# Two-layer FFN, RG-LRU and gated delta-rule trunk with state outputs

A Trainium2 kernel in Tile, and a series of changes to it. Each change is traced through the code, then its result is given.

For each of two layers the kernel runs a feed-forward phase, a mixer (RG-LRU recurrence and gated delta rule) and a second feed-forward phase over 320 tokens, 256 from the prompt and 64 from eight samples. Each projection is cut into `Unit`s of 3 × `nk` matmuls over high and low float32r splits, and a `Fill` object places these matmuls on TensorE between the mixer's own small matmuls. `boundary` applies the post-norm, adds the residual, splits the new `x` and writes `rsb2`, the reciprocal RMS that later `done` callbacks multiply in. PSUM is divided into three `mm`, four `sm` and one `st` bank; SBUF tiles come from tagged pools, many with a single slot. Tile derives all waits from the tile accesses, while TensorE instructions keep the order in which the code writes them.

## The inputs

The reference program's inputs, by name, type and shape:

~~~text
x_prompt: float32 [1, 256, 1024]
x_sample: float32 [8, 8, 1024]
state_conv: float32 [2, 8, 3, 2048]
state_rglru: float32 [2, 8, 512]
state_delta: float32 [2, 8, 4, 128, 128]
ffn1_norm_pre: float32 [2, 1024]
ffn1_w_up: float32 [2, 1024, 5632]
ffn1_w_down: float32 [2, 2816, 1024]
ffn1_norm_post: float32 [2, 1024]
mix_norm_pre: float32 [2, 1024]
w_in: float32 [2, 1024, 3080]
conv_w: float32 [2, 4, 2048]
conv_b_rg: float32 [2, 512]
rg_w_a: float32 [2, 8, 64, 64]
rg_b_a: float32 [2, 512]
rg_w_x: float32 [2, 8, 64, 64]
rg_b_x: float32 [2, 512]
rg_lambda: float32 [2, 512]
dn_a_log: float32 [2, 4]
dn_dt_bias: float32 [2, 4]
dn_norm_w: float32 [2, 128]
w_out: float32 [2, 1024, 1024]
mix_norm_post: float32 [2, 1024]
ffn2_norm_pre: float32 [2, 1024]
ffn2_w_up: float32 [2, 1024, 5632]
ffn2_w_down: float32 [2, 2816, 1024]
ffn2_norm_post: float32 [2, 1024]
final_norm: float32 [1024]
~~~

## The kernel

This version passes the check below. Parts that the changes do not touch are left out, as marked.

~~~python
from contextlib import ExitStack
import concourse.bass as bass
import concourse.tile as tile
from concourse import mybir
from concourse._compat import with_exitstack
from concourse.masks import make_identity
F32 = mybir.dt.float32
F32R = mybir.dt.float32r
I32 = mybir.dt.int32
AF = mybir.ActivationFunctionType
OP = mybir.AluOpType
PSUM = bass.MemoryType.PSUM
D = 1024
KD = 8
NP = 256
NB = 8
SL = 8
T = NP + NB * SL
DEPTH = 2
DFF = 2816
KF = 22
NH = 4
CCH = 2048
EPS = 1e-6
PADW = 3 + NP + NB * (3 + SL)
CVW = PADW - 3
NU = 10
HPO = 400
HPW = 0
HPB = 60
WX = 5
FS = 40
AP = 0
MP = 5
FP = 4
FK = [8, 8, 8, 8]
AQ = 0
SO = 0
ZM = 0
TK = 0
CM = (1, 1, 1)
HPX = 400
HPS = 200
HPQ = 0
XA = 4
SN = 3
PF = 1
WD = 10
WE = 20
XE = 4
PW = [1]
WT = [3, 3, 3, 7, 7]
PS = [(0, 1, 2), (0, 2, 1), (0, 2, 1)]
PO = [0, 0, -1, 0, 1, 1, -1, 2, 2, -1, 2, 1, -1]
XC = []
FL = [6, 37, 32, 9, 15, 8, 0, 14, 0, 11, 10, 4, 0, 11, 5, 0, 11, 12, 14, 6, 0, 11, 16]
FZ = [11, 11, 11, 22, 8, 17]
FY = [10, 10, 5, 3, 11, 6]
def bc(ap, n):
    return ap.to_broadcast([ap.shape[0], n])
def il(ap):
    return ap.rearrange("p (a b) -> p b a", a=2)
def hv(ap):
    return ap.rearrange("p (a b) -> p a b", a=2)
def pr(ap):
    return ap.rearrange("p (b a) -> p a b", a=2)
@with_exitstack
def trunk(ctx, tc, x_prompt, x_sample, state_conv, state_rglru, state_delta,
          ffn1_norm_pre, ffn1_w_up, ffn1_w_down, ffn1_norm_post,
          mix_norm_pre, w_in, conv_w, conv_b_rg, rg_w_a, rg_b_a, rg_w_x, rg_b_x,
          rg_lambda, dn_a_log, dn_dt_bias, dn_norm_w, w_out, mix_norm_post,
          ffn2_norm_pre, ffn2_w_up, ffn2_w_down, ffn2_norm_post, final_norm,
          y_prompt, y_sample, conv_p, rg_p, dn_p, conv_s, rg_s, dn_s):
    nc = tc.nc
    act, dve, pe, pool = nc.scalar.activation, nc.vector, nc.tensor, nc.gpsimd
    stt = dve.scalar_tensor_tensor
    ctx.enter_context(tc.manual_schedule(engines={mybir.EngineType.PE}))
    consts = ctx.enter_context(tc.tile_pool(name="consts", bufs=1))
    wts = ctx.enter_context(tc.tile_pool(name="wts", bufs=3))
    aux = ctx.enter_context(tc.tile_pool(name="aux", bufs=2))
    mmp = ctx.enter_context(tc.tile_pool(name="mmp", bufs=3, space=PSUM))
    smp = ctx.enter_context(tc.tile_pool(name="smp", bufs=4, space=PSUM))
    stp = ctx.enter_context(tc.tile_pool(name="stp", bufs=1, space=PSUM))
    tmp = ctx.enter_context(tc.tile_pool(name="tmp", bufs=2))
    HF = [slice(0, 64), slice(64, 128)]
    TOK = ((0, 128), (128, 256), (192, 320))
    C = {}
    rows = {}
    def mmtile():
        return mmp.tile([128, 512], F32, name="mm")
    def smtile():
        return smp.tile([128, 512], F32, name="sm")
    cnt = [0]
    def ptile():
        cnt[0] += 1
        return mmtile() if cnt[0] % 7 < 3 else smtile()
    def sttile():
        return stp.tile([128, 512], F32, name="st")
    def wload(src, r0, nk, c0, spare=False, sub=None, tok=None):
        raw = wts.tile([128, 8, 128], F32, name="raw", bufs=5)
        nc.sync.dma_start(raw[:, :nk], src[r0:r0 + nk * 128, c0:c0 + 128].rearrange("(k p) c -> p k c", p=128))
        if spare:
            w = aux.tile([128, 16, 128], F32R, name="aux")
            wh, wl = w[:, 0:8], w[:, 8:16]
        else:
            wh = wts.tile([128, 8, 128], F32R, name="wh")
            wl = wts.tile([128, 8, 128], F32R, name="wl")
# ... lines 108 to 116 left out
        def __init__(self, alloc, rows=128):
            self.alloc, self.rows, self.t = alloc, rows, None
        def ps(self):
            if self.t is None:
                self.t = self.alloc()
            return self.t[0:self.rows, 0:T]
    class Unit:
        def __init__(self, load, blk, xs, nk=8, k0=0, first=True, last=True, done=None, order=None):
            self.load, self.blk, self.xs, self.nk, self.k0 = load, blk, xs, nk, k0
            self.first, self.last, self.done, self.w, self.pos = first, last, done, None, 0
            self.seq = [(k, q) for k in order or range(nk) for q in range(3)]
# ... lines 128 to 134 left out
    class Fill:
        def __init__(self, units, spare=()):
            self.u, self.i, self.spare = units, 0, spare
        def prefetch(self, upto):
            for i, u in enumerate(self.u[:upto]):
                if u.w is None:
                    u.w = u.load(i in self.spare)
        def __call__(self, n):
            while n > 0 and self.i < len(self.u):
                u = self.u[self.i]
                self.prefetch(self.i + 3)
                u.mm()
                n -= 1
                if u.pos == 3 * u.nk:
                    self.i += 1
                    if u.done:
                        u.done(u.blk.t)
        def to(self, i):
            while self.i < min(i, len(self.u)):
                self(1)
        def inter(self, n, steps):
            us = self.u[self.i:self.i + n]
            self.prefetch(self.i + n)
            for _ in range(steps):
                for u in us:
                    u.mm()
                    u.mm()
                for u in us:
                    u.mm()
        def warm(self, n):
            u = self.u[0]
            for _ in range(n):
                pe.matmul(u.blk.ps(), u.w[0][:, 0, :], il(u.xs(False, 7)), start=True, stop=True)
        def inter_done(self, n, start=0):
            for u in self.u[start:n]:
                if u.done:
                    u.done(u.blk.t)
    ident = consts.tile([128, 128], F32, name="ident")
    ones = consts.tile([128, 128], F32, name="ones")
    eps_t = consts.tile([128, 1], F32, name="eps_t")
    x = consts.tile([128, KD, T], F32, name="x")
    hp = consts.tile([128, KD, T], F32, name="hp")
    xh = consts.tile([128, KD, T], F32R, name="xh")
    xl = consts.tile([128, KD, T], F32R, name="xl")
    acc = consts.tile([128, T], F32, name="acc")
    rsb2 = consts.tile([128, T], F32, name="rsb2")
    def xsplit(lo, k):
        return (xl if lo else xh)[:, k, :]
    def sqrt_table():
        act(tmp.tile([128, 1], F32, name="r2"), acc[:, 0:1], AF.Sqrt)
    def sqtile():
        return tmp.tile([128, T], F32, name="sq", bufs=3)
    def split_x(k, g):
        h = hv(xh[:, k])
        act(h, pr(x[:, k]), AF.Copy, scale=g)
        stt(hv(xl[:, k]), pr(x[:, k]), g, h.bitcast(F32), op0=OP.mult, op1=OP.subtract)
    def sumsq_mm(ps, s, start, stop):
        for t, (a, b) in enumerate(TOK):
            pe.matmul(ps[:, t:t + 1], s[:, a:b], ones[:, 0:1], start=start and t == 0, stop=stop,
                      skip_group_check=True)
    def rstd(ps, eps=None):
        rs = tmp.tile([128, 3], F32, name="rs")
        act(rs, ps[:, 0:3], AF.Sqrt, scale=1.0 / D, bias=eps_t if eps is None else eps)
        dve.reciprocal(rs, rs)
        return rs
    def rowbc(rs):
        rb = smtile()
        for t, (a, b) in enumerate(TOK):
            pe.transpose(rb[:, a:b], bc(rs[:, t:t + 1], 128), ident)
        return rb
    sq_first = {}
    def accum(i, n, s, eng=None):
        eng = eng or dve
        if i == 0:
            sq_first[0] = s
        elif i == 1:
            eng.tensor_add(acc, sq_first[0], s)
        elif i < n - 1:
            eng.tensor_add(acc, acc, s)
    def softplus(out, y, shape, scale_t):
        n = [0]
        def t():
            n[0] += 1
            return tmp.tile([128, 16], F32, name=f"sp{n[0]}")[:, 0:shape]
        ay, e, z, z2, p = t(), t(), t(), t(), t()
        stt(ay, y, -1.0, y, op0=OP.mult, op1=OP.max)
        act(e, ay, AF.Exp, scale=-1.0)
        dve.tensor_scalar(z, e, 2.0, None, op0=OP.add)
        dve.reciprocal(z, z)
        dve.tensor_mul(z, z, e)
        dve.tensor_mul(z2, z, z)
        dve.tensor_scalar(p, z2, 1.0 / 17, None, op0=OP.mult)
        for c in (15, 13, 11, 9, 7, 5, 3):
            stt(p, p, 1.0 / c, z2, op0=OP.add, op1=OP.mult)
        stt(p, p, 1.0, z, op0=OP.add, op1=OP.mult)
        dve.tensor_scalar(ay, y, 0.0, None, op0=OP.max)
        stt(p, p, 2.0, ay, op0=OP.mult, op1=OP.add)
        dve.tensor_mul(out, p, scale_t)
    LEV = (1, 2, 4, 8, 16, 32)
    mT, mN = {}, {}
    def vcol(nm, i):
        return C["vec"][:, 0, rows[nm] + i:rows[nm] + i + 1]
    def build_consts(sg):
        vr = sg.tile([128, 3, 128], F32, name="vr")
# ... lines 239 to 252 left out
        one = sg.tile([128, 128], F32, name="one")
        dve.tensor_scalar(one, rsb2[:, :128], 0.0, 1.0, op0=OP.min, op1=OP.max)
        U = C["U"] = consts.tile([128, 128], F32, name="U")
        pool.affine_select(out=U, in_=one, pattern=[[1, 128]], compare_op=OP.is_ge, fill=0.0, base=0,
                           channel_multiplier=-1)
        mnP = C["mnP"] = consts.tile([128, 128], F32, name="mnP")
        dve.tensor_scalar(mnP, U, 1.0, 1e30, op0=OP.subtract, op1=OP.mult)
        Lt = sg.tile([128, 128], F32, name="Lt")
        dve.tensor_scalar(Lt, U, -1.0, 1.0, op0=OP.mult, op1=OP.add)
        Us = sg.tile([128, 128], F32, name="Us")
        dve.tensor_sub(Us, U, ident)
        same8 = C["same8"] = consts.tile([128, 128], F32, name="same8")
        Bp = ident
        for s in LEV:
            s2 = 2 * s
            if s2 == 8:
                B = same8
            else:
                B = sg.tile([128, 128], F32, name="B", bufs=3)
# ... lines 272 to 278 left out
            d = sg.tile([128, 128], F32, name="Bd", bufs=2)
            dve.tensor_sub(d, B, Bp)
            if s == 1:
                mN[s] = consts.tile([128, 64], I32, name=f"mN{s}")
            else:
                mT[s] = consts.tile([128, 64], I32, name=f"mT{s}")
# ... lines 285 to 290 left out
        U8 = C["U8"] = consts.tile([128, 128], F32, name="U8")
        dve.tensor_mul(U8, U, same8)
        mn8 = C["mn8"] = consts.tile([128, 64], F32, name="mn8")
        identc = C["identc"] = consts.tile([128, 64], F32, name="identc")
        sel4 = C["sel4"] = consts.tile([128, 4], F32, name="sel4")
# ... lines 296 to 298 left out
        sel16 = C["sel16"] = consts.tile([128, 16], F32, name="sel16")
# ... lines 300 to 303 left out
        nal = C["nal"] = consts.tile([128, 2, NU], F32, name="nal")
        dtb = C["dtb"] = consts.tile([128, 2, NU], F32, name="dtb")
        sm0 = sg.tile([128, 2, 2, 4], F32, name="sm0")
# ... lines 307 to 317 left out
        mhalf = C["mhalf"] = consts.tile([128, NU], F32, name="mhalf")
        dve.memset(mhalf, -0.5)
        def late():
            vec = C["vec"] = consts.tile([128, 3, 128], F32, name="vec")
# ... lines 322 to 325 left out
            half_post = C["half_post"] = consts.tile([128, 4, 8], F32, name="half_post")
            for i, nm in enumerate(("f1post", "f2post")):
                act(half_post[:, 2 * i:2 * i + 2],
                    vec[:, 0, rows[nm]:rows[nm] + 16].rearrange("p (l k) -> p l k", l=2), AF.Copy, scale=0.5)
            hcw = C["hcw"] = consts.tile([128, 128], F32, name="hcw")
            dve.tensor_scalar(hcw, vec[:, 1], 0.5, None, op0=OP.mult)
# ... lines 332 to 335 left out
            nsp8 = C["nsp8"] = consts.tile([128, 8], F32, name="nsp8")
            sp8 = C["sp8"] = consts.tile([128, 8], F32, name="sp8")
            ln_ = sg.tile([128, 8], F32, name="ln_")
            dve.tensor_scalar(ln_, vec[:, 0, rows["lam"]:rows["lam"] + 8], -1.0, None, op0=OP.mult)
            m8 = sg.tile([128, 8], F32, name="m8")
            dve.memset(m8, -4.0)
            softplus(nsp8, ln_, 8, m8)
            dve.tensor_scalar(sp8, nsp8, -1.0, None, op0=OP.mult)
        return late
    def boundary(slast, gname, l, F, n, side):
        side = list(side) + [None] * 3
        cnt[0] = -1
        if side[0]:
            side[0]()
        st = sttile()
        sumsq_mm(st, acc, True, False)
        sumsq_mm(st, slast, False, True)
        if side[1]:
            side[1]()
        with tc.high_priority(offset=HPB):
            rs = rstd(st)
        rb = rowbc(rs)
        if side[2]:
            side[2]()
        F.warm(12)
        st2 = sttile()
        for k in range(KD):
            if k != 1:
                t = tmp.tile([128, T], F32, name="bt")
            with tc.high_priority(offset=HPB):
                dve.tensor_mul(t, hp[:, k], rb[:, :T])
                dve.tensor_add(x[:, k], x[:, k], t)
                split_x(k, vcol(gname, 8 * l + k))
            s = sqtile()
            act(s, x[:, k], AF.Square)
            accum(k, KD, s, pool if AP else dve)
            F.inter(n, 1)
        F.i = n
        F(8)
        sumsq_mm(st2, acc, True, False)
        sumsq_mm(st2, s, False, True)
        with tc.high_priority(offset=HPB):
            rs = rstd(st2)
        F(10)
        rb2 = rowbc(rs)
        act(rsb2, rb2[:, :T], AF.Copy)
    def xtoken():
        z = tmp.tile([128, 1], F32, name="tk", bufs=6)
        dve.tensor_scalar(z, x[:, WX, 0:1], 0.0, 0.0, op0=OP.max, op1=OP.min)
        return z
    def outblock(m, ps, col, nat=True):
        s = sqtile()
        if nat:
            v, s_, h_ = ps[:, :T], s, hp[:, m]
        else:
            v, s_, h_ = pr(ps[:, :T]), hv(s), hv(hp[:, m])
        act(s_, v, AF.Square)
        act(h_, v, AF.Copy, scale=col)
        accum(m, KD, s)
        return s
    class Ffn:
        def __init__(self, l, w_up, w_down, postcol, last=False, pre=FP):
# ... lines 398 to 400 left out
            self.fp = self.ex.enter_context(tc.tile_pool(name="ffn", bufs=2))
            self.gh = self.fp.tile([128, KF, T], F32R, name="gh", bufs=1)
            self.gl = self.fp.tile([128, KF, T], F32R, name="gl", bufs=1)
            def gsplit(lo, k):
                return (self.gl if lo else self.gh)[:, k, :]
            units = []
            self.pg = {}
            self.slast = None
            for j in range(KF):
                for c in range(2):
                    units.append(Unit(lambda a, j=j, c=c: wload(w_up[l], 0, 8, c * DFF + j * 128, a,
                                                                          *self.st0(2 * j + c)), Blk(ptile), xsplit,
                                      done=lambda ps, j=j, c=c: self.up_done(j, c, ps)))
# ... lines 414 to 422 left out
        def st0(self, i):
            if self.pre:
                return (dve, (False, xtoken)) if i == 4 else ()
            if i >= len(WT):
                return ()
            def tok():
                z = tmp.tile([128, 1], F32, name="tk", bufs=6)
                with tc.high_priority(offset=HPX):
                    dve.tensor_scalar(z, x[:, WT[i], 0:1], 0.0, 0.0, op0=OP.max, op1=OP.min)
                return z
            return (pool if i in PW else dve), (i == 0, tok)
        def up_done(self, j, c, ps):
            if c == 0:
                self.pg[j] = ps
                return
            t1 = self.fp.tile([128, T], F32, name="t1")
            t2 = self.fp.tile([128, T], F32, name="t2")
            dve.tensor_mul(t1, self.pg[j][:, :T], rsb2)
            act(t1, t1, AF.Silu)
            dve.tensor_mul(t2, ps[:, :T], rsb2)
            dve.tensor_mul(t2, t2, t1)
            h = hv(self.gh[:, j])
            act(h, pr(t2), AF.Copy)
            dve.tensor_sub(hv(self.gl[:, j]), pr(t2), h.bitcast(F32))
        def down_done(self, m, ps):
            if self.last:
                self.tail_block(m, ps)
            else:
                self.slast = outblock(m, ps, self.postcol(m))
        def run(self, mids=()):
            F = self.F
            F.inter_done(self.n)
            for i, f in mids:
                F.to(i)
                f()
            F.to(2 * KF + 12)
            sqrt_table()
            F.to(len(F.u))
            self.ex.close()
            return self.slast
        def run_last(self):
            F = self.F
            F.inter_done(self.n)
            fin = self.fp
            self.gfb = fin.tile([128, D], F32, name="gfb", bufs=1)
            nc.gpsimd.dma_start(self.gfb, bass.AP(tensor=final_norm.tensor, offset=final_norm.offset,
                                                  ap=[[0, 128], [1, D]]))
            xT = (aux.tile([128, 2, D], F32, name="aux"), fin.tile([128, 1, D], F32, name="xT2", bufs=1))
            hT = (fin.tile([128, 2, D], F32, name="hT", bufs=1), fin.tile([128, 1, D], F32, name="hT2", bufs=1))
            for m in range(KD):
                F.to(2 * KF + 3 * m)
                F(18)
                self.xpose(x[:, m], xT, m)
                if m:
                    self.xpose(self.hm, hT, m - 1)
                if m == KD - 1:
                    st = sttile()
                    sumsq_mm(st, acc, True, False)
                    sqrt_table()
            F.to(len(F.u))
            sumsq_mm(st, self.slast, False, True)
            self.xpose(self.hm, hT, KD - 1)
            rs = rstd(st)
            ss = tmp.tile([128, 3], F32, name="rs")
            gfb = self.gfb
            xT = (xT[0][:, 0], xT[0][:, 1], xT[1][:, 0])
            hT = (hT[0][:, 0], hT[0][:, 1], hT[1][:, 0])
            yg = hp.rearrange("p k t -> p (k t)")[:, :D]
            r2a = sqtile()
            r2s = [r2a[:, t:t + 1] for t in range(3)]
            for t in range(3):
                stt(xT[t], hT[t], rs[:, t:t + 1], xT[t], op0=OP.mult, op1=OP.add)
                act(hT[t], xT[t], AF.Square, accum_out=ss[:, t:t + 1])
                if t == 1:
                    nc.gpsimd.tensor_mul(yg, xT[t], gfb)
                act(r2s[t], ss[:, t:t + 1], AF.Sqrt, scale=1.0 / D, bias=eps_t)
            for t in (0, 1, 2):
                dve.reciprocal(r2s[t], r2s[t])
                if t == 1:
                    act(xT[t], yg, AF.Copy, scale=r2s[t])
                else:
                    stt(xT[t], xT[t], r2s[t], gfb, op0=OP.mult, op1=OP.mult)
                if t < 2:
                    (nc.sync, nc.scalar)[t].dma_start(y_prompt[0, 128 * t:128 * t + 128], xT[t])
                else:
                    nc.sync.dma_start(y_sample.rearrange("b s d -> (b s) d"), xT[t][64:128])
            self.ex.close()
        def xpose(self, src, dst, m):
            ps = ptile()
            for t, (a, b) in enumerate(TOK):
                pe.transpose(ps[:, t * 128:(t + 1) * 128], src[:, a:b], ident)
            for i, (a, b) in enumerate(((0, 256), (256, 384))):
                act(dst[i][:, :, m * 128:(m + 1) * 128], ps[:, a:b].rearrange("p (t c) -> p t c", c=128), AF.Copy)
        def tail_block(self, m, ps):
            s = sqtile()
            act(s, ps[:, :T], AF.Square)
            self.hm = tmp.tile([128, T], F32, name="bt")
            act(self.hm, ps[:, :T], AF.Copy, scale=self.postcol(m))
            accum(m, KD, s)
            self.slast = s
    def rowtile():
        return consts.tile([27, 512], F32, name="row", bufs=2)
    def state_prep(l):
        stT = consts.tile([128, 16, 24], F32, name="stT")
        rows_ = {}
        def load(qs):
            for q in qs:
                rows_[q] = rowtile()[0:24]
                nc.gpsimd.dma_start(rows_[q], state_conv[l].rearrange("b j c -> (b j) c")[:, q * 512:(q + 1) * 512])
        def xp(qs):
            for q in qs:
                sp = smtile()
                for c in range(4):
                    pe.transpose(sp[:, c * 24:(c + 1) * 24], rows_[q][:, c * 128:(c + 1) * 128], ident[0:24, 0:24])
                act(stT[:, 4 * q:4 * q + 4].rearrange("p a b -> p (a b)"), sp[:, 0:96], AF.Copy)
        def first():
            xp((2, 1))
            load((3, 0))
        return lambda: load((2, 1)), stT, first, lambda: xp((3, 0))
    class Mixer:
        def __init__(self, l, side):
            self.l, self.stT, self.late_state = l, side[1], side[3]
            self.ex = ExitStack()
            self.mp = self.ex.enter_context(tc.tile_pool(name="mix", bufs=1))
            wsr = tmp.tile([128, 8, 8], F32, name="wsr", bufs=1)
            wsh = tmp.tile([128, 8, 8], F32R, name="wsh", bufs=1)
            wsl = tmp.tile([128, 8, 8], F32R, name="wsl", bufs=1)
# ... lines 550 to 570 left out
            self.nct = consts.tile([128, 16, 27], F32, name="nct")
            self.rgl = consts.tile([128, 4, 9], F32, name="rgl")
# ... lines 573 to 578 left out
        def mt(self, shape, name, bufs=1, dt=F32):
            return self.mp.tile(shape, dt, name=name, bufs=bufs)
        def ptok(self, name):
            t = self.mt([128, NH * T], name)
            return t[:, 0:NH * NP].rearrange("p (h i) -> p h i", h=NH), \
                t[:, NH * NP:].rearrange("p (h i) -> p h i", h=NH)
# ... lines 585 to 587 left out
            def cwc(w):
                i = (l * 4 + w) * 16 + ct
                return C["hcw"][:, i:i + 1] if tanh else vec[:, 1, i:i + 1]
# ... lines 591 to 629 left out
        def scal_done(self, ps):
            sc8 = self.sc8 = self.mt([8, 512], "PY", 2)
            dve.tensor_mul(sc8[:, 0:320], ps[0:8, :T], rsb2[0:8])
            dve.tensor_mul(sc8[:, 320:384], ps[0:8, 256:320], rsb2[0:8, 256:320])
        def k_done(self, h, ps):
            self.conv(8 + h, ps, self.ka[:, h], self.kas[:, h])
        def q_done(self, h, ps):
            self.conv(4 + h, ps, self.qa[:, h], self.qas[:, h])
        def v_done(self, h, ps):
            self.conv(12 + h, ps, self.va[:, h], self.vas[:, h])
        def rg_done(self, c, ps):
            self.conv(c, ps, self.xr[:, c, 0:NP], self.xr[:, c, NP:T])
        def token(self, a):
            t = self.mt([128, 1], "tok", 2)
            dve.tensor_scalar(t, a, 0.0, 0.0, op0=OP.max, op1=OP.min)
            return t
        def gate_done(self, c, ps):
            assert self.scanned
            t = tmp.tile([128, T], F32, name="bt")
            dve.tensor_mul(t, ps[:, :T], rsb2)
            act(t, t, AF.Gelu_apprx_tanh, bias=self.tok)
            dve.tensor_mul(self.xr[:, c], self.xr[:, c], t)
        def z_done(self, h, ps):
            if h == 0:
                self.zz = self.mt([128, 4, T], "ka")
            dve.tensor_mul(self.zz[:, h], ps[:, :T], rsb2)
        def run(self):
# ... lines 657 to 662 left out
            def flat(a):
                return a.rearrange("p u c -> p (u c)")
# ... lines 665 to 672 left out
            L = mt([128, 2, NU], "L")
# ... lines 674 to 684 left out
            def sumsq_units(c0, src, srcs, hs):
                for h in hs:
# ... lines 687 to 692 left out
                    else:
                        sx = tmp.tile([128, NH, 64], F32, name="sqs")
# ... lines 695 to 708 left out
            G = mt([128, 52], "G")
            GE = mt([128, 62], "GE")
# ... lines 711 to 752 left out
            def tok(u0, src, srcs, dst, scl, sums=None):
# ... lines 754 to 766 left out
                for i in range(n):
                    u = u0 + i
                    act(dst[:, u], ps[:, i * 128:(i + 1) * 128], AF.Copy, scale=scl[:, u:u + 1])
            def tok_v(u0):
                tok(u0, va, vas, vn, nk)
            F(FL[4])
# ... lines 773 to 802 left out
            def Aq(u, h):
                return nA[HF[h], u, HF[h]] if u < 8 else nAs[HF[h], u - 8]
            def mb(m, n):
                return m.unsqueeze(1).to_broadcast([m.shape[0], n, 64])
            def quads(us, lhs, rhs):
                ps = smtile()
                for i, u in enumerate(us):
                    for h in range(2):
                        pe.matmul(ps[HF[h], 64 * i:64 * i + 64], lhs(u, h), rhs(u, h), start=True, stop=True)
                return ps[:, 0:64 * len(us)].rearrange("p (u c) -> p u c", c=64)
# ... lines 813 to 839 left out
            def qsum():
                sumsq_units(10, qa, qas, (3, 4))
                dve.tensor_scalar(qss, ssp[:, 10:20], 128.0 * EPS, 128.0 * EPS * EPS, op0=OP.mult, op1=OP.add)
# ... lines 843 to 845 left out
            SS = []
            pool.memset(kz, 0.0)
            def kq_prep():
# ... lines 849 to 853 left out
                for p in range(2):
                    S = aux.tile([128, 2, NB, 128], F32, name="aux")
# ... lines 856 to 875 left out
            def qsq(*hs):
                return lambda: sumsq_units(10, qa, qas, hs)
            def kqs(p, hh):
                return lambda: skq(p, hh)
# ... lines 880 to 882 left out
            for li, s in enumerate(LEV[1:]):
# ... lines 884 to 889 left out
                Y = {}
# ... lines 891 to 899 left out
                for a, b in grp:
                    n = b - a
                    z = quads(range(a, b), lambda u, h: Nt[HF[h], u], lambda u, h: Y[a][HF[h], u - a])
                    with tc.high_priority(offset=HPO):
# ... lines 904 to 906 left out
                        else:
                            for h in range(2):
                                dve.transpose(Nt[64 * h:64 * h + 32, a:b, 32:64], z[64 * h + 32:64 * h + 64, :, 0:32])
            Nf = mt([128, 8, 128], "DN4")
            pool.memset(Nf[64:128, :, 0:64], 0.0)
            act(Nf[0:64, :, 0:64], Nt[0:64, 0:8], AF.Copy)
            act(Nf[64:128, :, 64:128], Nt[64:128, 0:8], AF.Copy)
            F(FZ[5])
            ps = smtile()
            for u in range(8):
                pe.matmul(ps[64:128, 64 * u:64 * u + 64], nA[0:64, u, 64:128], Tt[0:64, u], start=True, stop=True)
            ys = mt([128, 8, 64], "PY", 2)
            act(flat(ys[64:128]), ps[64:128], AF.Copy)
            F(FY[5])
            ps = smtile()
            for u in range(8):
                pe.matmul(ps[0:64, 64 * u:64 * u + 64], ys[64:128, u], Nt[64:128, u], start=True, stop=True)
            act(Nf[0:64, :, 64:128], ps[0:64].rearrange("p (u c) -> p u c", c=64), AF.Copy)
            F.to(13)
            F(FL[9])
            for u0 in (0, 4, 8):
                tok_v(u0)
                F(FL[10])
            oss = mt([128, NU], "oss")
            fs = mt([128, NU], "fs")
            por = mt([128, NU * 128], "qa").rearrange("p (u c) -> p u c", c=128)
            ots = {}
            def scale_o(u0, n):
                for i in range(n):
                    act(sqtile()[:, 0:128], por[:, u0 + i], AF.Square, accum_out=oss[:, u0 + i:u0 + i + 1])
                us = slice(u0, u0 + n)
                stt(fs[:, us], oss[:, us], 1.0 / 128, qss[:, us], op0=OP.mult, op1=OP.add)
                pool.tensor_tensor(fs[:, us], fs[:, us], mhalf[:, us], op=OP.pow)
                for i in range(n):
                    if SO:
                        dve.tensor_scalar(por[:, u0 + i], por[:, u0 + i], fs[:, u0 + i:u0 + i + 1], None, op0=OP.mult)
                    else:
                        act(por[:, u0 + i], por[:, u0 + i], AF.Copy, scale=fs[:, u0 + i:u0 + i + 1])
            def bank4(f):
                ps = smtile()
                for h in range(NH):
                    f(ps[:, h * 128:(h + 1) * 128], h)
                return ps.rearrange("p (h c) -> p h c", h=NH)
            def rg():
                F.to(17)
                F(FL[11])
                rt, it = hp[:, 4:8], hp[:, 0:4]
                for c in range(4):
                    for i, (dst, bn) in enumerate(((rt, "ba"), (it, "bx"))):
                        ps = smtile()
                        pe.matmul(ps[:, :T], self.wbd[:, i, c], xr[:, c], start=True, stop=True)
                        act(dst[:, c], ps[:, :T], AF.Tanh, scale=0.5, bias=vcol(bn, 4 * l + c))
                        F(FL[12])
                aa = mt([128, 4, T], "vo")
                for c in range(4):
                    i8 = 4 * l + c
                    n4, p4 = C["nsp8"][:, i8:i8 + 1], C["sp8"][:, i8:i8 + 1]
                    act(aa[:, c], rt[:, c], AF.Exp, scale=n4, bias=n4)
                    act(rt[:, c], rt[:, c], AF.Tanh, scale=p4, bias=p4)
                for c in range(4):
                    stt(it[:, c], it[:, c], 1.0, xr[:, c], op0=OP.add, op1=OP.mult)
                    a2 = mt([128, T], "a2", 2)
                    if AQ:
                        pool.tensor_mul(a2, aa[:, c], aa[:, c])
                    else:
                        act(a2, aa[:, c], AF.Square)
                    stt(rt[:, c], a2, 1.0, rt[:, c], op0=OP.add, op1=OP.mult)
                for c in range(4):
                    act(rt[:, c], rt[:, c], AF.Sqrt, scale=0.25)
                    dve.tensor_mul(it[:, c], it[:, c], rt[:, c])
                    h0 = vec[:, 2, 32 * l + c:32 * l + 32:4]
                    ts_ = mt([128, NB], "ts_", 2)
                    dve.tensor_mul(ts_, aa[:, c, NP:T:SL], h0)
                    dve.tensor_add(it[:, c, NP:T:SL], it[:, c, NP:T:SL], ts_)
                    pool.memset(aa[:, c, 0:1], 0.0)
                    pool.memset(aa[:, c, NP:T:SL], 0.0)
                    dve.tensor_tensor_scan(xr[:, c], aa[:, c], it[:, c], 0.0, op0=OP.mult, op1=OP.add)
                rgl = self.rgl
                pool.tensor_copy(rgl[:, :, 0:1], xr[:, :, NP - 1:NP])
                pool.tensor_copy(rgl[:, :, 1:9], xr[:, :, NP + SL - 1:T:SL])
                self.scanned = True
            S1 = mt([128, NH, 128], "S1")
            for t in range(2):
                u0 = 4 * t
                if t:
                    rg()
                    ps = bank4(lambda d, h: pe.matmul(d, ka[:, h, 128:256], S1[:, h], start=True, stop=True))
                    with tc.high_priority(offset=HPO):
                        for h in range(NH):
                            stt(vn[:, u0 + h], ps[:, h], negEG[:, u0 + h:u0 + h + 1], vn[:, u0 + h],
                                op0=OP.mult, op1=OP.add)
                    F(FL[13])
                ps = bank4(lambda d, h: pe.matmul(d, Nf[:, u0 + h], vn[:, u0 + h], start=True, stop=True))
                with tc.high_priority(offset=HPO):
                    for h in range(NH):
                        act(vn[:, u0 + h], ps[:, h], AF.Copy, scale=dd[:, u0 + h:u0 + h + 1])
                F(FL[14])
                ps = bank4(lambda d, h: pe.matmul(d, kd[:, u0 + h], vn[:, u0 + h], start=True, stop=True))
                F(FL[15])
                po = smtile()
                for h in range(NH):
                    d = po[:, h * 128:(h + 1) * 128]
                    if t:
                        pe.matmul(d, qg[:, h, 0:128], S1[:, h], start=True, stop=False)
                    pe.matmul(d, at[:, u0 + h], vn[:, u0 + h], start=t == 0, stop=True)
                with tc.high_priority(offset=HPO):
                    if t == 0:
                        dve.tensor_copy(S1, ps)
                    else:
                        for h in range(NH):
                            stt(S1[:, h], S1[:, h], eGL[:, u0 + h:u0 + h + 1], ps[:, h], op0=OP.mult, op1=OP.add)
                act(por[:, u0:u0 + 4], po.rearrange("p (u c) -> p u c", c=128), AF.Copy)
                F(FL[16])
                scale_o(u0, 4)
            nc.gpsimd.dma_start(dn_p[l, 0].rearrange("h d e -> d h e"), S1)
            with tc.high_priority(offset=HPO):
                for p in range(2):
                    u = 8 + p
                    stt(vn[:, u], kso[:, 0, p], negEG[:, u:u + 1], vn[:, u], op0=OP.mult, op1=OP.add)
            F(FL[17])
            ps = smtile()
            for p in range(2):
                u = 8 + p
                for h in range(2):
                    pe.matmul(ps[HF[h], 128 * p:128 * p + 128], Nt[HF[h], u], vn[HF[h], u], start=True, stop=True)
            with tc.high_priority(offset=HPO):
                for p in range(2):
                    u = 8 + p
                    act(vn[:, u], ps[:, 128 * p:128 * p + 128], AF.Copy, scale=dd[:, u:u + 1])
            F(FL[18])
            pso = smtile()
            for p in range(2):
                u = 8 + p
                pe.matmul(pso[:, p * 128:p * 128 + 128], ats[:, p], vn[:, u], start=True, stop=True)
            dve.tensor_add(por[:, 8:10], pso[:, 0:256].rearrange("p (u c) -> p u c", c=128), kso[:, 1])
            scale_o(8, 2)
            ves = []
            for p in range(2):
                ve = mt([128, 4, 128], ("nA", "at")[p])
                pool.tensor_tensor(ve, vn[:, 8 + p].unsqueeze(1).to_broadcast([128, 4, 128]),
                                   sel4.unsqueeze(2).to_broadcast([128, 4, 128]), op=OP.mult)
                ves.append(ve)
            F.to(21)
            zz = self.zz
            if ZM:
                gp = mt([128, 1], "gp")
                act(gp, hp[:, 7, 0:1], AF.Gelu_apprx_tanh)
                self.tok = tok = self.token(gp)
                for h in range(NH):
                    t = tmp.tile([128, T], F32, name="bt")
                    act(t, zz[:, h], AF.Tanh, scale=0.5, bias=tok)
                    stt(zz[:, h], t, 1.0, zz[:, h], op0=OP.add, op1=OP.mult)
            else:
                tok = self.token(hp[:, 7, 0:1])
                for h in range(NH):
                    act(zz[:, h], zz[:, h], AF.Silu, bias=tok)
                self.tok = self.token(zz[:, 3, 0:1])
            mh = {0: mt([128, 4, T], "vo", 1, F32R), 1: None}
            ml = {}
            for p in range(2):
                u = 8 + p
                S = SS[p]
                ve = ves[p]
                F(FL[19])
                ps2 = [smtile() for _ in range(4)]
                for j in range(4):
                    r = slice(32 * j, 32 * j + 32)
                    pe.matmul(ps2[j], kd[r, u], ve[r], start=True, stop=True)
                for j in range(4):
                    sv4 = S[:, j // 2, 4 * (j % 2):4 * (j % 2) + 4].rearrange("p b e -> p (b e)")
                    dve.tensor_add(sv4, sv4, ps2[j])
                for h in range(2):
                    nc.gpsimd.dma_start(dn_s[l][:, 2 * p + h].rearrange("b d e -> d b e"), S[:, h])
            mh[1] = mt([128, 4, T], "kd", 1, F32R)
            ml[1] = mt([128, 4, T], "vn", 1, F32R)
            def finish_o(u0, n, c0, cw):
                pt = smtile()
                for i in range(n):
                    pe.transpose(pt[:, i * 128:(i + 1) * 128], por[:, u0 + i], ident)
                v = zz[:, :, c0:c0 + cw]
                dve.tensor_mul(v, pt[:, 0:n * 128].rearrange("p (h i) -> p h i", h=NH), v)
                dnw = vec[:, 2, 64 + l:65 + l]
                act(mh[1][:, :, c0:c0 + cw], v, AF.Copy, scale=dnw)
                stt(ml[1][:, :, c0:c0 + cw], v, dnw, mh[1][:, :, c0:c0 + cw].bitcast(F32), op0=OP.mult, op1=OP.subtract)
            def split_r(c):
                act(mh[0][:, c], xr[:, c], AF.Copy)
                dve.tensor_sub(ml[0][:, c], xr[:, c], mh[0][:, c].bitcast(F32))
            for t in range(2):
                finish_o(4 * t, 4, 128 * t, 128)
                F(FL[21])
            finish_o(8, 2, NP, 64)
            ml[0] = mt([128, 4, T], "qa", 1, F32R)
            for c in range(4):
                F.to(22 + c)
                split_r(c)
            self.msplit = lambda lo, k: (ml if lo else mh)[k // 4][:, k % 4]
            F.inter(2, 4)
            F.to(31)
            sqrt_table()
            F.to(24 + KD)
            F.to(25 + KD)
            self.ex.close()
            return self.slast
        def out_done(self, m, ps):
            self.slast = outblock(m, ps, vcol("mpost", 8 * self.l + m), False)
        def outputs(self):
            l, rgl, nct = self.l, self.rgl, self.nct
            def rg_out():
                ps = smtile()
                for c in range(4):
                    pe.transpose(ps[0:9, c * 128:(c + 1) * 128], rgl[:, c], ident)
                rgo = rowtile()[0:9]
                act(rgo, ps[0:9], AF.Copy)
                nc.gpsimd.dma_start(rg_p[l], rgo[0:1])
                nc.gpsimd.dma_start(rg_s[l], rgo[1:9])
            def cv(q):
                ps = smtile()
                for c in range(4):
                    pe.transpose(ps[0:27, c * 128:(c + 1) * 128], nct[:, 4 * q + c], ident)
                nco = rowtile()
                act(nco, ps[0:27], AF.Copy)
                nc.gpsimd.dma_start(conv_p[l, 0][:, q * 512:(q + 1) * 512], nco[0:3])
                nc.gpsimd.dma_start(conv_s[l].rearrange("b j c -> (b j) c")[:, q * 512:(q + 1) * 512], nco[3:27])
            def a():
                rg_out()
                cv(0)
            def b():
                cv(1)
                cv(2)
            return [a, b, lambda: cv(3)]
    def ffn1(l, pre=FP):
        return Ffn(l, ffn1_w_up, ffn1_w_down, lambda m: C["half_post"][:, l, m:m + 1], pre=pre)
    def ffn2(l):
        return Ffn(l, ffn2_w_up, ffn2_w_down, lambda m: C["half_post"][:, 2 + l, m:m + 1], last=l == DEPTH - 1)
    ph = ffn1(0, 0)
    vr0 = ph.fp.tile([16, 128], F32, name="vr0", bufs=1)
    nc.scalar.dma_start(vr0, ffn1_norm_pre.rearrange("l (k p) -> (l k) p", p=128))
    xtok = ph.fp.tile([128, 3, D], F32, name="xtok", bufs=1)
# ... lines 1145 to 1150 left out
    act(tmp.tile([128, 1], F32, name="r2"), eps_t, AF.Sqrt)
    dve.tensor_copy(ph.gh[:, 0], bc(ones[:, 0:1], T))
    gp0 = ph.fp.tile([128, 16], F32, name="gp0", bufs=1)
    F = ph.F
    ph.n = n = SN
    cnt[0] = -1
    def dummies(m):
        ps = sttile()
        for _ in range(m):
            pe.matmul(ps[:, :T], ph.gh[:, 0, :128], ph.gh[:, 0], start=True, stop=True)
# ... lines 1161 to 1183 left out
    XB = 4
# ... lines 1185 to 1197 left out
    ss = tmp.tile([128, 3], F32, name="rs")
# ... lines 1199 to 1203 left out
    eps2 = tmp.tile([128, 1], F32, name="r2")
    dve.tensor_scalar(eps2, x[:, XE, 0:1], 0.0, EPS, op0=OP.min, op1=OP.max)
    rs = rstd(ss, eps2)
    rb2 = smtile()
    for t, r in enumerate((128, 128, 64)):
        pe.transpose(rb2[:, t * 128:t * 128 + r], bc(rs[0:r, t:t + 1], 128), ident[0:r, 0:r])
# ... lines 1210 to 1212 left out
    def consts_a():
        late.append(build_consts(sgx.enter_context(tc.tile_pool(name="stg", bufs=1))))
    def consts_b():
        late[0]()
        sgx.close()
    for l in range(DEPTH):
        side = state_prep(l)
        mids = [(14, side[0])]
        if l == 0:
            mids = [(4, consts_a), (10, consts_b)] + mids
        s = ph.run(mids)
        mx = Mixer(l, side)
        boundary(s, "mpre", l, mx.F, mx.n, [None, side[2]])
        s = mx.run()
        ph = ffn2(l)
        boundary(s, "f2pre", l, ph.F, ph.n, mx.outputs())
        if l + 1 < DEPTH:
            nxt_side = None
            s = ph.run()
            ph = ffn1(l + 1)
            boundary(s, "f1pre", l + 1, ph.F, ph.n, [])
        else:
            ph.run_last()
_INS = ['x_prompt', 'x_sample', 'state_conv', 'state_rglru', 'state_delta',
        'ffn1_norm_pre', 'ffn1_w_up', 'ffn1_w_down', 'ffn1_norm_post',
# ... lines 1238 to 1240 left out
_OUTS = [((1, 256, 1024), 'float32'), ((8, 8, 1024), 'float32'), ((2, 1, 3, 2048), 'float32'),
         ((2, 1, 512), 'float32'), ((2, 1, 4, 128, 128), 'float32'), ((2, 8, 3, 2048), 'float32'),
         ((2, 8, 512), 'float32'), ((2, 8, 4, 128, 128), 'float32')]
def kernel(**inputs):
# ... lines 1245 to 1248 left out
    from concourse.bass_utils import run_bass_kernel_spmd as _run
    nc = _bacc.Bacc("TRN2", target_bir_lowering=False, num_devices=1)
    arrays, args = {}, []
    for name in _INS:
        a = _np.ascontiguousarray(inputs[name])
        arrays[f"in_{name}_dram"] = a
        args.append(nc.dram_tensor(f"in_{name}_dram", a.shape, _mybir.dt.from_np(a.dtype), kind="ExternalInput").ap())
    for i, (shape, dtype) in enumerate(_OUTS):
        dt = _mybir.dt.from_np(_np.dtype(dtype))
        args.append(nc.dram_tensor(f"out_{i}_dram", shape, dt, kind="ExternalOutput").ap())
# ... lines 1259 to 1263 left out
~~~

## The check

Each version is built for the chip and then run in the instruction-level simulator with its race detector on. The run must end, and the outputs must be finite and agree with the reference within bounds. A version can fail by a data race (a PSUM bank conflict among them), a semaphore race, a deadlock, NaN or inf, wrong values, a read of memory that it has not written, or a refusal by the build. The simulator fills memory that was never written with NaN and refuses most reads of bytes that still belong to an earlier tile. Tile gives a tile its slot at its first write; tiles of one tag take their slots in the order in which the code first writes them, while other ready work may be reordered; a deadlock over slots is found when the kernel is built.

## Change 1, to the kernel above

~~~diff
--- before.py
+++ after.py
@@ -53,7 +53,7 @@
 PS = [(0, 1, 2), (0, 2, 1), (0, 2, 1)]
 PO = [0, 0, -1, 0, 1, 1, -1, 2, 2, -1, 2, 1, -1]
 XC = []
-FL = [6, 37, 32, 9, 15, 8, 0, 14, 0, 11, 10, 4, 0, 11, 5, 0, 11, 12, 14, 6, 0, 11, 16]
+FL = [14, 37, 32, 9, 15, 8, 0, 14, 0, 11, 10, 4, 0, 11, 5, 0, 11, 12, 14, 6, 0, 11, 16]
 FZ = [11, 11, 11, 22, 8, 17]
 FY = [10, 10, 5, 3, 11, 6]
 def bc(ap, n):
@@ -342,7 +342,7 @@
             softplus(nsp8, ln_, 8, m8)
             dve.tensor_scalar(sp8, nsp8, -1.0, None, op0=OP.mult)
         return late
-    def boundary(slast, gname, l, F, n, side):
+    def boundary(slast, gname, l, F, n, side, ahead=0):
         side = list(side) + [None] * 3
         cnt[0] = -1
         if side[0]:
@@ -371,7 +371,7 @@
             accum(k, KD, s, pool if AP else dve)
             F.inter(n, 1)
         F.i = n
-        F(8)
+        F(ahead)
         sumsq_mm(st2, acc, True, False)
         sumsq_mm(st2, s, False, True)
         with tc.high_priority(offset=HPB):
@@ -1109,13 +1109,15 @@
             return self.slast
         def out_done(self, m, ps):
             self.slast = outblock(m, ps, vcol("mpost", 8 * self.l + m), False)
-        def outputs(self):
+        def outputs(self, fp):
             l, rgl, nct = self.l, self.rgl, self.nct
+            rows4 = fp.tile([128, 2, D], F32, name="hT", bufs=1).rearrange("p a b -> p (a b)")
+            row1 = fp.tile([128, 1, D], F32, name="hT2", bufs=1)
             def rg_out():
                 ps = smtile()
                 for c in range(4):
                     pe.transpose(ps[0:9, c * 128:(c + 1) * 128], rgl[:, c], ident)
-                rgo = rowtile()[0:9]
+                rgo = row1[0:9, 0, 0:512]
                 act(rgo, ps[0:9], AF.Copy)
                 nc.gpsimd.dma_start(rg_p[l], rgo[0:1])
                 nc.gpsimd.dma_start(rg_s[l], rgo[1:9])
@@ -1225,12 +1227,12 @@
         boundary(s, "mpre", l, mx.F, mx.n, [None, side[2]])
         s = mx.run()
         ph = ffn2(l)
-        boundary(s, "f2pre", l, ph.F, ph.n, mx.outputs())
+        boundary(s, "f2pre", l, ph.F, ph.n, mx.outputs(ph.fp), 8)
         if l + 1 < DEPTH:
             nxt_side = None
             s = ph.run()
             ph = ffn1(l + 1)
-            boundary(s, "f1pre", l + 1, ph.F, ph.n, [])
+            boundary(s, "f1pre", l + 1, ph.F, ph.n, [], 8)
         else:
             ph.run_last()
 _INS = ['x_prompt', 'x_sample', 'state_conv', 'state_rglru', 'state_delta',
~~~

The change moves the eight fill steps after the mixer boundary's block loop into `FL[0]`, keeps them at the other boundaries through `ahead`, and puts `rgo` in the feed-forward pool under tag `hT2`, with `rows4` declared under `hT`. Two things are to be checked: whether `run_last` can still obtain the single `hT` and `hT2` slots, and whether no mixer `done` reads `rsb2` before `boundary` writes it.

`rows4` appears only in its own declaration. Nothing writes it, and Tile gives a slot at the first write, so tag `hT` stays free for `run_last`. `row1` is written by `act(rgo, ps[0:9], AF.Copy)` on exactly the nine rows that the stores to `rg_p` and `rg_s` read. These lines run as `side[0]` of the boundary before `ph.run_last()`, and neither store depends on anything there. The `hT2` slot therefore comes back before `xpose` needs it. Layer 0's pool gains 8192 + 4096 bytes per partition, below the 20480 that `gfb`, `xT2`, `hT` and `hT2` take in layer 1.

A `done` is called only by `Fill.__call__` at `u.pos == 3 * u.nk` or by `inter_done`. In the mixer boundary `warm` and `inter` call none, `F(ahead)` with 0 runs no step, and `F(10)` runs 10 of unit `n`'s 24. Then comes `act(rsb2, rb2[:, :T], AF.Copy)`, and `mx.run()` starts after that. 10 + 14 equals 8 + 10 + 6, so the fill positions after the use of `FL[0]`, which is among the lines left out, do not move. The other boundaries run 18 steps, also below 24.

Verdict: it passes the check.

Result: the version passed the check.

## Change 2, to the kernel above

This one passes the check and is taken as given; a later change starts from it.

~~~diff
--- before.py
+++ after.py
@@ -924,9 +924,6 @@
             act(Nf[0:64, :, 64:128], ps[0:64].rearrange("p (u c) -> p u c", c=64), AF.Copy)
             F.to(13)
             F(FL[9])
-            for u0 in (0, 4, 8):
-                tok_v(u0)
-                F(FL[10])
             oss = mt([128, NU], "oss")
             fs = mt([128, NU], "fs")
             por = mt([128, NU * 128], "qa").rearrange("p (u c) -> p u c", c=128)
@@ -985,10 +982,61 @@
                 pool.tensor_copy(rgl[:, :, 0:1], xr[:, :, NP - 1:NP])
                 pool.tensor_copy(rgl[:, :, 1:9], xr[:, :, NP + SL - 1:T:SL])
                 self.scanned = True
+            def sample_v():
+                with tc.high_priority(offset=HPO):
+                    for p in range(2):
+                        u = 8 + p
+                        stt(vn[:, u], kso[:, 0, p], negEG[:, u:u + 1], vn[:, u], op0=OP.mult, op1=OP.add)
+            def sample_solve():
+                ps = smtile()
+                for p in range(2):
+                    u = 8 + p
+                    for h in range(2):
+                        pe.matmul(ps[HF[h], 128 * p:128 * p + 128], Nt[HF[h], u], vn[HF[h], u], start=True, stop=True)
+                with tc.high_priority(offset=HPO):
+                    for p in range(2):
+                        u = 8 + p
+                        act(vn[:, u], ps[:, 128 * p:128 * p + 128], AF.Copy, scale=dd[:, u:u + 1])
+            def sample_out():
+                pso = smtile()
+                for p in range(2):
+                    u = 8 + p
+                    pe.matmul(pso[:, p * 128:p * 128 + 128], ats[:, p], vn[:, u], start=True, stop=True)
+                with tc.high_priority(offset=HPO):
+                    dve.tensor_add(por[:, 8:10], pso[:, 0:256].rearrange("p (u c) -> p u c", c=128), kso[:, 1])
+                for p in range(2):
+                    ve = mt([128, 4, 128], ("nA", "Tt")[p])
+                    pool.tensor_tensor(ve, vn[:, 8 + p].unsqueeze(1).to_broadcast([128, 4, 128]),
+                                       sel4.unsqueeze(2).to_broadcast([128, 4, 128]), op=OP.mult)
+                    ves.append(ve)
+                scale_o(8, 2)
+            def sample_update(p):
+                ps2 = [smtile() for _ in range(4)]
+                for j in range(4):
+                    r = slice(32 * j, 32 * j + 32)
+                    pe.matmul(ps2[j], kd[r, 8 + p], ves[p][r], start=True, stop=True)
+                for j in range(4):
+                    sv4 = SS[p][:, j // 2, 4 * (j % 2):4 * (j % 2) + 4].rearrange("p b e -> p (b e)")
+                    dve.tensor_add(sv4, sv4, ps2[j])
+                for h in range(2):
+                    nc.gpsimd.dma_start(dn_s[l][:, 2 * p + h].rearrange("b d e -> d b e"), SS[p][:, h])
+            ves = []
+            tok_v(8)
+            F(7)
+            sample_v()
+            tok_v(0)
+            F(7)
+            tok_v(4)
+            sample_solve()
+            F(7)
             S1 = mt([128, NH, 128], "S1")
             for t in range(2):
                 u0 = 4 * t
                 if t:
+                    F(2)
+                    sample_update(0)
+                    F(15)
+                    sample_update(1)
                     rg()
                     ps = bank4(lambda d, h: pe.matmul(d, ka[:, h, 128:256], S1[:, h], start=True, stop=True))
                     with tc.high_priority(offset=HPO):
@@ -1001,6 +1049,8 @@
                     for h in range(NH):
                         act(vn[:, u0 + h], ps[:, h], AF.Copy, scale=dd[:, u0 + h:u0 + h + 1])
                 F(FL[14])
+                if t == 0:
+                    sample_out()
                 ps = bank4(lambda d, h: pe.matmul(d, kd[:, u0 + h], vn[:, u0 + h], start=True, stop=True))
                 F(FL[15])
                 po = smtile()
@@ -1019,33 +1069,6 @@
                 F(FL[16])
                 scale_o(u0, 4)
             nc.gpsimd.dma_start(dn_p[l, 0].rearrange("h d e -> d h e"), S1)
-            with tc.high_priority(offset=HPO):
-                for p in range(2):
-                    u = 8 + p
-                    stt(vn[:, u], kso[:, 0, p], negEG[:, u:u + 1], vn[:, u], op0=OP.mult, op1=OP.add)
-            F(FL[17])
-            ps = smtile()
-            for p in range(2):
-                u = 8 + p
-                for h in range(2):
-                    pe.matmul(ps[HF[h], 128 * p:128 * p + 128], Nt[HF[h], u], vn[HF[h], u], start=True, stop=True)
-            with tc.high_priority(offset=HPO):
-                for p in range(2):
-                    u = 8 + p
-                    act(vn[:, u], ps[:, 128 * p:128 * p + 128], AF.Copy, scale=dd[:, u:u + 1])
-            F(FL[18])
-            pso = smtile()
-            for p in range(2):
-                u = 8 + p
-                pe.matmul(pso[:, p * 128:p * 128 + 128], ats[:, p], vn[:, u], start=True, stop=True)
-            dve.tensor_add(por[:, 8:10], pso[:, 0:256].rearrange("p (u c) -> p u c", c=128), kso[:, 1])
-            scale_o(8, 2)
-            ves = []
-            for p in range(2):
-                ve = mt([128, 4, 128], ("nA", "at")[p])
-                pool.tensor_tensor(ve, vn[:, 8 + p].unsqueeze(1).to_broadcast([128, 4, 128]),
-                                   sel4.unsqueeze(2).to_broadcast([128, 4, 128]), op=OP.mult)
-                ves.append(ve)
             F.to(21)
             zz = self.zz
             if ZM:
@@ -1063,20 +1086,6 @@
                 self.tok = self.token(zz[:, 3, 0:1])
             mh = {0: mt([128, 4, T], "vo", 1, F32R), 1: None}
             ml = {}
-            for p in range(2):
-                u = 8 + p
-                S = SS[p]
-                ve = ves[p]
-                F(FL[19])
-                ps2 = [smtile() for _ in range(4)]
-                for j in range(4):
-                    r = slice(32 * j, 32 * j + 32)
-                    pe.matmul(ps2[j], kd[r, u], ve[r], start=True, stop=True)
-                for j in range(4):
-                    sv4 = S[:, j // 2, 4 * (j % 2):4 * (j % 2) + 4].rearrange("p b e -> p (b e)")
-                    dve.tensor_add(sv4, sv4, ps2[j])
-                for h in range(2):
-                    nc.gpsimd.dma_start(dn_s[l][:, 2 * p + h].rearrange("b d e -> d b e"), S[:, h])
             mh[1] = mt([128, 4, T], "kd", 1, F32R)
             ml[1] = mt([128, 4, T], "vn", 1, F32R)
             def finish_o(u0, n, c0, cw):
~~~

## Change 3, on top of change 2

~~~diff
--- before.py
+++ after.py
@@ -1086,6 +1086,20 @@
                 self.tok = self.token(zz[:, 3, 0:1])
             mh = {0: mt([128, 4, T], "vo", 1, F32R), 1: None}
             ml = {}
+            for p in range(2):
+                u = 8 + p
+                S = SS[p]
+                ve = ves[p]
+                F(FL[19])
+                ps2 = [smtile() for _ in range(4)]
+                for j in range(4):
+                    r = slice(32 * j, 32 * j + 32)
+                    pe.matmul(ps2[j], kd[r, u], ve[r], start=True, stop=True)
+                for j in range(4):
+                    sv4 = S[:, j // 2, 4 * (j % 2):4 * (j % 2) + 4].rearrange("p b e -> p (b e)")
+                    dve.tensor_add(sv4, sv4, ps2[j])
+                for h in range(2):
+                    nc.gpsimd.dma_start(dn_s[l][:, 2 * p + h].rearrange("b d e -> d b e"), S[:, h])
             mh[1] = mt([128, 4, T], "kd", 1, F32R)
             ml[1] = mt([128, 4, T], "vn", 1, F32R)
             def finish_o(u0, n, c0, cw):
@@ -1100,10 +1114,10 @@
             def split_r(c):
                 act(mh[0][:, c], xr[:, c], AF.Copy)
                 dve.tensor_sub(ml[0][:, c], xr[:, c], mh[0][:, c].bitcast(F32))
-            for t in range(2):
-                finish_o(4 * t, 4, 128 * t, 128)
+            F(36)
+            for u0, n, c0, cw in ((8, 2, NP, 64), (0, 4, 0, 128), (4, 4, 128, 128)):
+                finish_o(u0, n, c0, cw)
                 F(FL[21])
-            finish_o(8, 2, NP, 64)
             ml[0] = mt([128, 4, T], "qa", 1, F32R)
             for c in range(4):
                 F.to(22 + c)
~~~

The change places a loop of sample-state updates and `dn_s` stores after the `zz` activations, adds `F(36)`, and runs `finish_o` on the sample units first. Two things are to be checked: whether each `SS[p]` receives the product of `kd` and `ves[p]` exactly once before its final store, and whether the fill steps after `F.to(21)` stop before any unit that needs `self.msplit`.

`sample_update(0)` and `sample_update(1)` are still called under `if t:`, ahead of `rg()`. Each multiplies `kd[r, 8 + p]` by `ves[p][r]` into four banks, adds them into `SS[p]` in place and stores both halves to `dn_s`. The new loop binds `S = SS[p]` and `ve = ves[p]` and runs the same four matmuls with `u = 8 + p`. No line between the two writes either operand: `mh[1]` takes tag `kd` only after the loop.

So `dve.tensor_add(sv4, sv4, ps2[j])` adds the same product a second time. Tile makes this add wait until the first store has read `S`, and the second store follows the add. What remains in `dn_s` is the earlier state plus twice the update, for both values of `p` and in both layers.

The fills come to 2 × 6 + 36 + 3 × 11 = 81 steps. Counted from index 21, four units hold 96, so they end inside index 24; `F.to(22 + c)` reaches 25 and `self.msplit` is set next. `por` took its sample rows from `pso` and `kso` earlier, so the error stays in the sample delta state, which disagrees with the reference.

Verdict: it gives wrong values.

Result: the version gave wrong values.

~~~text
output 0 (1, 256, 1024): relative error 4.114e-06 (under 2e-2 is asked for); farthest at (0, 211, 595): -3.910984516143799 for -3.911017656326294
output 1 (8, 8, 1024): relative error 3.219e-06 (under 2e-2 is asked for); farthest at (7, 0, 193): 3.628777027130127 for 3.628800868988037
output 2 (2, 1, 3, 2048): relative error 2.617e-06 (under 2e-2 is asked for); farthest at (1, 0, 2, 1025): 1.4863665103912354 for 1.4863810539245605
output 3 (2, 1, 512): relative error 2.642e-06 (under 2e-2 is asked for); farthest at (1, 0, 57): 3.6140851974487305 for 3.614069938659668
output 4 (2, 1, 4, 128, 128): relative error 5.393e-06 (under 2e-2 is asked for); farthest at (1, 0, 2, 26, 90): 0.830001711845398 for 0.8300132751464844
[cut]
~~~

## Change 4, to the kernel above

~~~diff
--- before.py
+++ after.py
@@ -53,17 +53,15 @@
 PS = [(0, 1, 2), (0, 2, 1), (0, 2, 1)]
 PO = [0, 0, -1, 0, 1, 1, -1, 2, 2, -1, 2, 1, -1]
 XC = []
-FL = [6, 37, 32, 9, 15, 8, 0, 14, 0, 11, 10, 4, 0, 11, 5, 0, 11, 12, 14, 6, 0, 11, 16]
+FL = [14, 37, 32, 9, 15, 8, 0, 14, 0, 11, 10, 4, 0, 11, 5, 0, 11, 12, 14, 6, 0, 11, 16]
 FZ = [11, 11, 11, 22, 8, 17]
 FY = [10, 10, 5, 3, 11, 6]
 def bc(ap, n):
     return ap.to_broadcast([ap.shape[0], n])
 def il(ap):
     return ap.rearrange("p (a b) -> p b a", a=2)
-def hv(ap):
-    return ap.rearrange("p (a b) -> p a b", a=2)
 def pr(ap):
-    return ap.rearrange("p (b a) -> p a b", a=2)
+    return ap.rearrange("p (b a) -> p b a", a=2)
 @with_exitstack
 def trunk(ctx, tc, x_prompt, x_sample, state_conv, state_rglru, state_delta,
           ffn1_norm_pre, ffn1_w_up, ffn1_w_down, ffn1_norm_post,
@@ -185,9 +183,9 @@
     def sqtile():
         return tmp.tile([128, T], F32, name="sq", bufs=3)
     def split_x(k, g):
-        h = hv(xh[:, k])
+        h = il(xh[:, k])
         act(h, pr(x[:, k]), AF.Copy, scale=g)
-        stt(hv(xl[:, k]), pr(x[:, k]), g, h.bitcast(F32), op0=OP.mult, op1=OP.subtract)
+        stt(il(xl[:, k]), pr(x[:, k]), g, h.bitcast(F32), op0=OP.mult, op1=OP.subtract)
     def sumsq_mm(ps, s, start, stop):
         for t, (a, b) in enumerate(TOK):
             pe.matmul(ps[:, t:t + 1], s[:, a:b], ones[:, 0:1], start=start and t == 0, stop=stop,
@@ -342,13 +340,12 @@
             softplus(nsp8, ln_, 8, m8)
             dve.tensor_scalar(sp8, nsp8, -1.0, None, op0=OP.mult)
         return late
-    def boundary(slast, gname, l, F, n, side):
+    def boundary(st, slast, gname, l, F, n, side):
         side = list(side) + [None] * 3
         cnt[0] = -1
         if side[0]:
             side[0]()
-        st = sttile()
-        sumsq_mm(st, acc, True, False)
+        F.warm(4)
         sumsq_mm(st, slast, False, True)
         if side[1]:
             side[1]()
@@ -360,8 +357,7 @@
         F.warm(12)
         st2 = sttile()
         for k in range(KD):
-            if k != 1:
-                t = tmp.tile([128, T], F32, name="bt")
+            t = tmp.tile([128, T], F32, name="bt")
             with tc.high_priority(offset=HPB):
                 dve.tensor_mul(t, hp[:, k], rb[:, :T])
                 dve.tensor_add(x[:, k], x[:, k], t)
@@ -371,7 +367,6 @@
             accum(k, KD, s, pool if AP else dve)
             F.inter(n, 1)
         F.i = n
-        F(8)
         sumsq_mm(st2, acc, True, False)
         sumsq_mm(st2, s, False, True)
         with tc.high_priority(offset=HPB):
@@ -388,7 +383,8 @@
         if nat:
             v, s_, h_ = ps[:, :T], s, hp[:, m]
         else:
-            v, s_, h_ = pr(ps[:, :T]), hv(s), hv(hp[:, m])
+            v = ps[:, :T].rearrange("p (b a) -> p a b", a=2)
+            s_, h_ = (t.rearrange("p (a b) -> p a b", a=2) for t in (s, hp[:, m]))
         act(s_, v, AF.Square)
         act(h_, v, AF.Copy, scale=col)
         accum(m, KD, s)
@@ -441,9 +437,9 @@
             act(t1, t1, AF.Silu)
             dve.tensor_mul(t2, ps[:, :T], rsb2)
             dve.tensor_mul(t2, t2, t1)
-            h = hv(self.gh[:, j])
+            h = il(self.gh[:, j])
             act(h, pr(t2), AF.Copy)
-            dve.tensor_sub(hv(self.gl[:, j]), pr(t2), h.bitcast(F32))
+            dve.tensor_sub(il(self.gl[:, j]), pr(t2), h.bitcast(F32))
         def down_done(self, m, ps):
             if self.last:
                 self.tail_block(m, ps)
@@ -457,9 +453,13 @@
                 f()
             F.to(2 * KF + 12)
             sqrt_table()
+            F.to(2 * KF + 3 * (KD - 1))
+            F(FS)
+            st = sttile()
+            sumsq_mm(st, acc, True, False)
             F.to(len(F.u))
             self.ex.close()
-            return self.slast
+            return st, self.slast
         def run_last(self):
             F = self.F
             F.inter_done(self.n)
@@ -1104,9 +1104,12 @@
             F.to(31)
             sqrt_table()
             F.to(24 + KD)
+            F(FL[22])
+            st = sttile()
+            sumsq_mm(st, acc, True, False)
             F.to(25 + KD)
             self.ex.close()
-            return self.slast
+            return st, self.slast
         def out_done(self, m, ps):
             self.slast = outblock(m, ps, vcol("mpost", 8 * self.l + m), False)
         def outputs(self):
@@ -1220,17 +1223,17 @@
         mids = [(14, side[0])]
         if l == 0:
             mids = [(4, consts_a), (10, consts_b)] + mids
-        s = ph.run(mids)
+        st, s = ph.run(mids)
         mx = Mixer(l, side)
-        boundary(s, "mpre", l, mx.F, mx.n, [None, side[2]])
-        s = mx.run()
+        boundary(st, s, "mpre", l, mx.F, mx.n, [None, side[2]])
+        st, s = mx.run()
         ph = ffn2(l)
-        boundary(s, "f2pre", l, ph.F, ph.n, mx.outputs())
+        boundary(st, s, "f2pre", l, ph.F, ph.n, mx.outputs())
         if l + 1 < DEPTH:
             nxt_side = None
-            s = ph.run()
+            st, s = ph.run()
             ph = ffn1(l + 1)
-            boundary(s, "f1pre", l + 1, ph.F, ph.n, [])
+            boundary(st, s, "f1pre", l + 1, ph.F, ph.n, [])
         else:
             ph.run_last()
 _INS = ['x_prompt', 'x_sample', 'state_conv', 'state_rglru', 'state_delta',
~~~

The change replaces `hv` with `il` in the split writes, sums `acc` into `st` before each phase's last unit ends, adds `F.warm(4)`, and moves eight fill steps into `FL[0]`. Two things are to be checked: whether `il` outputs and `pr` inputs agree in shape and element order, and whether `acc` is complete and the single `st` slot free when the early `sumsq_mm` runs.

`il` gives a [128, 160, 2] view with element (b, a) at column 160a + b. The new `pr` gives the same shape with (b, a) at column 2b + a. Column 160a + b of `xh`, `xl`, `gh` and `gl` thus receives token 2b + a, and `h`, the third operand, is itself an `il` view. `outblock` spells out [128, 2, 160] views on both sides, so the redefined `pr` does not reach it.

`accum` writes `acc` for blocks 1 to 6 and nothing for block 7. `F.to(2 * KF + 3 * (KD - 1))` ends blocks 0 to 6 at three units each; in the mixer `F.to(24 + KD)` does so through index 31. The next write of `acc` is in `boundary`'s block loop, after this read.

The printed earlier holders of the `st` slot are done by then: `st2` was last read by `rstd(st2)` in the preceding boundary, and a tile of `dummies` is touched by TensorE alone. No printed `sttile()` call stands between the new one and `rstd(st)`. The Trainium skill's PSUM page says a first matmul clears written-bits only in its own bank, so `F.warm(4)`, writing `u.blk.ps()`, leaves the open sum intact. `F.warm(12)` later writes that same tile again.

Verdict: it passes the check.

Result: the version passed the check.
